# A change to a kernel

A Trainium2 kernel in Tile for eight cores. Each change is traced through the code before it is run; then its result is given, and at the end why.

## The inputs

From the reference program:

~~~python
D_MODEL = 1024
BATCH = 1
SEQ = 512
DEPTH = 1
GDN_HEADS = 8
GDN_HEAD_DIM = 128
GDN_WIDTH = GDN_HEADS * GDN_HEAD_DIM
CONV_WIDTH = 4
GDN_CHUNK = 64
FOX_HEADS = 16
FOX_HEAD_DIM = 64
FOX_WIDTH = FOX_HEADS * FOX_HEAD_DIM
FOX_BLOCK = 128
D_FF = -(-8 * D_MODEL // (3 * 256)) * 256
EPS = 1e-6
IN_SPLITS = (
    GDN_WIDTH, GDN_WIDTH, GDN_WIDTH,
    GDN_WIDTH,
    GDN_HEADS, GDN_HEADS,
    FOX_WIDTH, FOX_WIDTH, FOX_WIDTH,
    FOX_HEADS,
    FOX_WIDTH,
    D_MODEL, D_MODEL,
)
D_IN = sum(IN_SPLITS)
kernel_name = "hybrid_gdn_fox_gated_merge"
_drawn_inputs = setup_float32
def setup_float32(seed: int = 0) -> dict:
    key = jax.random.key(0)
    ks = jax.random.split(key, 20)
    f32 = jnp.float32
    def dense(k, fan_in, fan_out):
        return jax.random.normal(k, (DEPTH, fan_in, fan_out), f32) * fan_in ** -0.5
    def gain(k, n):
        return 1.0 + 0.02 * jax.random.normal(k, (DEPTH, n), f32)
    x = jax.random.normal(ks[0], (BATCH, SEQ, D_MODEL), f32)
    dt = jnp.exp(jax.random.uniform(ks[5], (DEPTH, GDN_HEADS), f32,
                                    minval=np.log(1e-3), maxval=np.log(1e-1)))
    return {
        "x": x,
        "norm_mix_w": gain(ks[1], D_MODEL),
        "w_in": dense(ks[2], D_MODEL, D_IN),
        "conv_w": jax.random.normal(ks[3], (DEPTH, CONV_WIDTH, 3 * GDN_WIDTH), f32) * CONV_WIDTH ** -0.5,
        "a_log": jnp.log(jax.random.uniform(ks[4], (DEPTH, GDN_HEADS), f32, minval=1.0, maxval=16.0)),
        "dt_bias": dt + jnp.log(-jnp.expm1(-dt)),
        "gdn_norm_w": gain(ks[6], GDN_HEAD_DIM),
        "fox_f_bias": jax.random.uniform(ks[7], (DEPTH, FOX_HEADS), f32, minval=1.0, maxval=4.0),
        "w_branch_a": dense(ks[8], GDN_WIDTH, D_MODEL),
        "w_branch_b": dense(ks[9], FOX_WIDTH, D_MODEL),
        "w_out": dense(ks[10], D_MODEL, D_MODEL),
        "norm_ffn_w": gain(ks[11], D_MODEL),
        "w_gate": dense(ks[12], D_MODEL, D_FF),
        "w_up": dense(ks[13], D_MODEL, D_FF),
        "w_down": dense(ks[14], D_FF, D_MODEL),
        "norm_final_w": 1.0 + 0.02 * jax.random.normal(ks[15], (D_MODEL,), f32),
    }
def setup_float32(seed=0):
    import zlib
    import numpy as np
    out = dict(_drawn_inputs(seed))
    spreads = {}
    factors = {'norm_mix_w': 4.354, 'gdn_norm_w': 8.0, 'norm_ffn_w': 13.378, 'norm_final_w': 8.189}
    for name, (base, spread) in spreads.items():
        noise = np.random.default_rng([zlib.crc32(name.encode()), seed]).standard_normal(out[name].shape)
        drawn = base * np.exp(spread * noise) if base else spread * noise
        out[name] = __import__('jax').numpy.asarray(drawn.astype(out[name].dtype))
    for name, factor in factors.items():
        out[name] = (out[name] * factor).astype(out[name].dtype)
    return out
def setup_inputs():
    return {k: jnp.asarray(v).astype(jnp.bfloat16) for k, v in setup_float32(0).items()}
~~~

## The kernel

This version passes the check below. Parts that the changes do not touch are left out, as marked.

~~~python
import numpy as np
import ml_dtypes
from concourse import mybir, bass
AF = mybir.ActivationFunctionType
OP = mybir.AluOpType
BF = mybir.dt.bfloat16
F32 = mybir.dt.float32
AX = ("core_a", "core_b", "hbm")
GRP = [list(range(8))]
def input_shard_spec():
    return {
        "w_gate": (None, None, AX),
        "w_up": (None, None, AX),
        "w_down": (None, AX, None),
        "a_log": (None, AX),
        "dt_bias": (None, AX),
        "fox_f_bias": (None, AX),
    }
def _consts():
    i = np.arange(128)
    ident = np.eye(128)
    triu = (i[:, None] <= i[None, :]).astype(np.float32)
# ... lines 23 to 31 left out
def kernel(tc, ins, outs):
# ... lines 33 to 36 left out
    V, A, PE, G = nc.vector, nc.scalar, nc.tensor, nc.gpsimd
# ... lines 38 to 41 left out
    def mm(o, l, r, start, stop, tr=False):
        return PE.matmul(o, l, r, start=start, stop=stop, skip_group_check=True, is_transpose=tr or None)
    def act(o, i, f, **k):
        return A.activation(o, i, f, **k)
    def table(name):
        A.preload_act_table_set(name)
    NLE, EXP = "natural_log_exp_and_others", "exp_and_others"
    ET = mybir.EngineType
    with tc.sbuf_pool(name="sb", bufs=1) as sb, tc.psum_pool(name="ps", bufs=1) as ps, \
            tc.manual_schedule(engines={ET.PE, ET.Activation, nc.vector.engine, nc.sync.engine}):
        def T(shape, dt, name, tag=None, bufs=None):
            tag = tag or SHARE.get(name)
            if tag is None:
                return sb.tile(shape, dt, name=name)
            return sb.tile(shape, dt, name=name, tag=tag, bufs=bufs or 1)
        SHARE = {}
# ... lines 58 to 68 left out
        def P(tag, shape, dt=F32):
            _n[0] += 1
            return ps.tile(shape, dt, name=f"{tag}{_n[0]}", tag=tag, bufs={"tu": 2, "w": 1, "y": 2, "x": 3}[tag])
# ... lines 72 to 95 left out
        def keep_warm(n):
            for _ in range(n):
                mm(warm[:], zero[:, 0:128], zero[:], True, True)
# ... lines 99 to 120 left out
        def load_w(name, off):
            t = T([128, 8, 128], BF, "w_" + name)
            nc.sync.dma_start(out=t[:], in_=w[:, bass.ds(pid * 128 + off, 128)].rearrange("(k p) c -> p k c", p=128))
            ws[name] = t
# ... lines 125 to 147 left out
        TRIU, SL, CM = big[:, 0, :], big[:, 1, :], big[:, 2, :]
        MASK = [big[:, 3 + i, :] for i in range(7)]
# ... lines 150 to 159 left out
        V.tensor_copy(cols[:, 0:8], pcl[:, 0:8])
        def flat(t):
            return t[:].rearrange("p a b -> p (a b)")
        def bcol(c, k, n=128):
            return c.unsqueeze(2).to_broadcast([128, k, n])
        pkh = [P("y", [128, 2, 128]) for _ in range(2)]
        def k_tile(i):
            for k in range(8):
                mm(pkh[i // 2][:, i % 2, :], ws["k"][:, k, :], xnT[i][:, k, :], i % 2 == 0 and k == 0, k == 7)
        dgs = []
        def x_scale(i):
            junk = T([128, 1024], BF, f"junk{i}")
            if i == 1:
                V.tensor_tensor_reduce(junk[:], xt[i][:], xt[i][:], 1.0, 0.0, OP.mult, OP.add, accum_out=ssx[:, i:i + 1])
            else:
                act(junk[:], xt[i][:], AF.Square, accum_out=ssx[:, i:i + 1])
            act(lnx[:, i:i + 1], ssx[:, i:i + 1], AF.Ln, scale=1.0 / 1024, bias=eps[:, 0:1])
            act(rsx[:, i:i + 1], lnx[:, i:i + 1], AF.Exp, scale=-0.5)
        def x_diag(i):
            dg = T([128, 128], BF, f"dg{i}", "dg", 2)
            V.tensor_scalar(dg[:], ident[:], rsx[:, i:i + 1], None, OP.mult)
            dgs.append(dg)
        def x_tr(i):
            pts = [P("x" if i % 2 == 0 else "tu", [128, 4, 128]) for _ in range(2)]
            for hh in range(2):
                for k in range(4):
                    mm(pts[hh][:, k, :], xt[i][:, (4 * hh + k) * 128:(4 * hh + k + 1) * 128], dgs[i][:], k == 0, True)
            return pts
        def x_ev(i, pts, hh, on_act):
            if on_act:
                for k in range(4):
                    act(xnT[i][:, 4 * hh + k, :], pts[hh][:, k, :], AF.Copy, scale=nmw[:, 4 * hh + k:4 * hh + k + 1])
            else:
                V.tensor_tensor(xnT[i][:, 4 * hh:4 * hh + 4, :], pts[hh][:], bcol(nmw[:, 4 * hh:4 * hh + 4], 4), OP.mult)
# ... lines 194 to 201 left out
        def g_tile(i):
            for k in range(8):
                mm(pg[:, i, :], xnT[i][:, k, :], w4[:, k, :], i == 0 and k == 0, k == 7)
# ... lines 205 to 230 left out
        p3 = x_tr(3)
        A.copy(pads["k"][:, 3:259], flat(pkh[0]))
        x_ev(3, p3, 0, False)
        x_ev(3, p3, 1, True)
        V.tensor_scalar(coef[:, 0:1], coef[:, 0:1], -1.0, None, OP.mult)
        pg = P("w", [128, 4, 4])
        k_tile(2)
# ... lines 238 to 243 left out
        id2 = T([128, 128], BF, "id2")
        G.tensor_scalar(id2[:], ident[:], 2.0, None, OP.mult)
        hgw = T([128, 1], F32, "hgw")
        G.tensor_scalar(hgw[:], gnw, 0.5, None, OP.mult)
        hnfw = T([128, 8], F32, "hnfw")
        G.tensor_scalar(hnfw[:], nfw, 0.5, None, OP.mult)
        fq = [T([128, 512], BF, f"fq{h}") for h in range(2)]
        G.memset(fq[0][64:128, :], 0.0)
        G.memset(fq[1][0:64, :], 0.0)
        VV = [T([128, 4, 128], BF, f"V{h}") for h in range(2)]
        G.memset(VV[0][:, :, 64:128], 0.0)
# ... lines 255 to 257 left out
        def proj_chunks(name, p, swap=False):
            for i in range(4):
                for k in range(8):
                    l, r = (xnT[i][:, k, :], ws[name][:, k, :]) if swap else (ws[name][:, k, :], xnT[i][:, k, :])
                    mm(p[:, i, :], l, r, i == 0 and k == 0, k == 7)
                if i < 3:
                    yield 0.55
# ... lines 265 to 271 left out
        nbr2 = T([128, 4], F32, "nbr2")
        rk = T([128, 4], F32, "rk")
        lt = T([128, 4, 128], BF, "lt")
        Uf = []
        q2k = {}
        def gates():
            g_tile(3)
            zt = T([128, 4, 4], F32, "zt")
            na = T([128, 4, 4], F32, "na")
            V.tensor_tensor(zt[:], pg[:], bias4[:].unsqueeze(1).to_broadcast([128, 4, 4]), OP.add)
            V.scalar_tensor_tensor(flat(na), flat(zt), -1.0, flat(zt), OP.mult, OP.min)
            act(na[:], na[:], AF.Exp)
            act(na[:], na[:], AF.Ln, bias=1.0)
            V.tensor_tensor(zt[:], zt[:], sgn[:], OP.mult)
            V.scalar_tensor_tensor(flat(zt), flat(zt), 0.0, flat(na), OP.max, OP.add)
            V.tensor_tensor(gt[:], zt[:], coef[:].unsqueeze(1).to_broadcast([128, 4, 4]), OP.mult)
            table(EXP)
            act(beta[:], gt[:, :, 1], AF.Exp)
            G.tensor_copy(ghl[:, 0, :, :], gt[:].rearrange("p n j -> p j n"))
            G.tensor_tensor(ghl[:, 1, :, :], gt[:].rearrange("p n j -> p j n"), ghl[:, 0, :, :], OP.subtract)
            V.tensor_tensor(gtri[:], TRIU.unsqueeze(1).to_broadcast([128, 4, 128]), bcol(gt[:, :, 0], 4), OP.mult)
        def gdn():
            k2 = T([128, 4, 128], BF, "c2_k")
            sqk = T([128, 4, 128], BF, "sqk")
            c2["k"] = k2
            th = T([128, 512], BF, "th_k")
            pad = pads["k"]
            V.tensor_copy(pad[:, 259:515], flat(pkh[1]))
            gates()
            pcs = []
            def kconv(h):
                pc = P("tu", [128, 2, 128])
                for j in range(4):
                    mm(flat(pc), diag[:, 4 + j, :], pad[:, 256 * h + j:256 * h + j + 256], j == 0, j == 3)
                pcs.append(pc)
            kconv(0)
            yield 0.3
# ... lines 309 to 313 left out
            for h in range(2):
                act(th[:, 256 * h:256 * h + 256], flat(pcs[h]), AF.Tanh, scale=0.5)
            act(dT[:], pd[:], AF.Exp)
            for h in range(2):
                sl = slice(256 * h, 256 * h + 256)
                V.scalar_tensor_tensor(flat(k2)[:, sl], th[:, sl], 1.0, flat(pcs[h]), OP.add, OP.mult)
                V.tensor_tensor(flat(sqk)[:, sl], flat(k2)[:, sl], flat(k2)[:, sl], OP.mult)
            pcol = P("y", [128, 5, 4])
            for i in range(2):
# ... lines 323 to 327 left out
                for s in (1, 2, 3):
                    mm(pcol[:, 3:5, s:4], ones[:], gf[:, :, 0:4 - s], False, i == 1 and s == 3)
            act(ecol[:], pcol[:, 0:3, :], AF.Exp)
            negc = T([128, 8], F32, "negc")
            act(negc[:].rearrange("p (h n) -> p h n", h=2), pcol[:, 3:5, :], AF.Copy, scale=-1.0)
            nc.sync.dma_start(out=cdram[:].rearrange("m p -> p m"), in_=negc[:], allow_slow_non_contiguous=True)
            for h in range(2):
                nc.sync.dma_start(out=cb[h][:], in_=cdram[4 * h:4 * h + 4, :].rearrange("(o m) p -> o (m p)", o=1).partition_broadcast(128))
            load_w("ma", 8224)
            load_w("mb", 9248)
            for h in range(2):
                nc.sync.dma_start(out=xm[32 * h:32 * h + 32, :], in_=x[bass.ds(pid * 32 + 256 * h, 32), :])
# ... lines 340 to 346 left out
            for f in range(3):
                n = 128 if f < 2 else 96
                nc.sync.dma_start(out=wd[0:n, f, :], in_=ins["w_down"][0][f * 128:f * 128 + n, :])
            yield 1.2
# ... lines 351 to 354 left out
            for n in range(4):
                mm(pG[:, n, :], k2[:, n, :], k2[:, n, :], n == 0, True)
            V.tensor_scalar(sk[:], pss[:], 4e-6, None, OP.add)
            V.reciprocal(r2[:], sk[:])
            V.scalar_tensor_tensor(nbr2[:], r2[:], -1.0, beta[:], OP.mult, OP.mult)
            G.tensor_tensor(rk[:], sk[:], half4[:], OP.pow)
            yield 0.6
            L = [None] + [T([128, 4, 128], BF, f"L{lv}") for lv in range(1, 7)]
            TUs = [[T([128, 4, 128], BF, f"tu{g}_{i}") for i in range(2)] for g in range(2)]
            idb = ident[:].unsqueeze(1).to_broadcast([128, 2, 128])
            for g in range(2):
# ... lines 366 to 369 left out
                V.tensor_tensor(U1, lt[:, gs, :], MASK[0].unsqueeze(1).to_broadcast([128, 2, 128]), OP.mult)
                V.tensor_tensor(U1, U1, idb, OP.add)
                for lv in (1, 2):
                    V.tensor_tensor(L[lv][:, gs, :], lt[:, gs, :], MASK[lv].unsqueeze(1).to_broadcast([128, 2, 128]), OP.mult)
# ... lines 374 to 376 left out
            TU = [P("tu", [128, 4, 128]) for _ in range(2)]
            for g in range(2):
                for c in range(2):
                    mm(TU[g][:, c, :], TUs[g][0][:, 2 + c, :], ident[:], c == 0, False)
                mm(TU[g][:, 2:4, :], ident[:], TUs[g][0][:, 2:4, :], False, False)
                (A.copy if g == 0 else V.tensor_copy)(TUs[g][0][:, 0:2, :], TU[g][:, 0:2, :])
                yield FILL
            for lv in range(1, 7):
                last = lv == 6
                Ys = [None, None]
                def ystage(g):
                    cur = TUs[g][(lv - 1) % 2]
                    pY = P("y", [128, 2, 128])
                    for c in range(2):
                        mm(pY[:, c, :], L[lv][:, 2 * g + c, :], cur[:, c, :], c == 0, True)
                    Y = T([128, 2, 128], BF, f"Y{lv}_{g}", f"Y{g}", 2)
                    (V.tensor_copy if g == 0 else A.copy)(Y[:], pY[:])
                    Ys[g] = Y
                def tstage(g):
                    cur, nxt, Y = TUs[g][(lv - 1) % 2], TUs[g][lv % 2], Ys[g]
                    for c in range(2):
                        if not last:
                            mm(TU[g][:, c, :], cur[:, 2 + c, :], Y[:, c, :], False, True)
                        mm(TU[g][:, 2 + c, :], Y[:, c, :], cur[:, 2 + c, :], False, True)
                    o = 2 if last else 0
                    (A.copy if g == 0 else V.tensor_copy)(nxt[:, o:4, :], TU[g][:, o:4, :])
                for st in (ystage, tstage):
                    for g in range(2):
                        st(g)
                        yield FILL
            Uf.extend(TUs[n // 2][0][:, 2 + n % 2, :] for n in range(4))
        FILL = 0.8
        hrinv = T([128, 4], F32, "hrinv")
        br = T([128, 4], F32, "br")
        esr = T([128, 4], F32, "esr")
        egb = T([128, 4, 128], BF, "egb")
        qe = T([128, 4, 128], BF, "qe")
        vk = T([128, 4, 2, 128], BF, "vk")
        kq = T([128, 4, 2, 128], BF, "kq")
        dTm = T([128, 4, 128], BF, "dTm")
        sq_q = T([128, 512], BF, "sq_q")
        zz = T([128, 512], BF, "zz")
        live = {}
        done = set()
        def proj(name, swap=False):
            def g():
                p = live[name] = P("x", [128, 4, 128])
                yield from proj_chunks(name, p, swap)
                yield 0.55
            return g
        def pad_ev(name):
            return lambda: A.copy(pads[name][:, 3:], flat(live[name]))
        def conv(s, name):
            def g():
                pc = live["c" + name] = P("x", [128, 512])
                for j in range(4):
                    mm(pc[:], diag[:, s * 4 + j, :], pads[name][:, j:j + 512], j == 0, j == 3)
                yield 1.05
            return g
        def conv_ev(name):
            def f():
                pc = live["c" + name]
                th = T([128, 512], BF, "th_" + name)
                act(th[:], pc[:], AF.Tanh, scale=0.5)
                o = c2[name] = T([128, 4, 128], BF, "c2_" + name)
                V.scalar_tensor_tensor(flat(o), th[:], 1.0, pc[:], OP.add, OP.mult)
            return f
        def trans(nm):
            def g():
                p = live["t" + nm] = P("w", [128, 4, 128], BF)
                for n in range(4):
                    mm(p[:, n, :], c2[nm][:, n, :], ident[:], True, True, tr=True)
                yield 0.27
            return g
        def pk_ev():
            V.scalar_tensor_tensor(hrinv[:], sk[:], 0.5, rk[:], OP.mult, OP.mult)
            V.tensor_tensor(br[:], beta[:], rk[:], OP.mult)
            V.tensor_tensor(esr[:], ecol[:, 1, :], rk[:], OP.mult)
            G.tensor_tensor(dTm[:], dT[:], TRIU.unsqueeze(1).to_broadcast([128, 4, 128]), OP.mult)
            V.tensor_tensor(vk[:, :, 1, :], live["tk"][:], bcol(ecol[:, 0, :], 4), OP.mult)
            V.tensor_tensor(kq[:, :, 0, :], live["tk"][:], bcol(esr[:], 4), OP.mult)
        def pv_ev():
            V.tensor_tensor(vk[:, :, 0, :], live["tv"][:], bcol(hrinv[:], 4), OP.mult)
            done.add("v")
        def pe():
            p = live["e"] = P("w", [128, 4, 128])
            mm(p[:], ones[:], gtri[:], True, True)
            yield 0.27
        def pe_ev():
            act(egb[:], live["e"][:], AF.Exp)
            G.tensor_tensor(qe[:], c2["q"][:], egb[:], OP.mult)
            G.tensor_tensor(sq_q[:], flat(c2["q"]), flat(c2["q"]), OP.mult)
            done.add("e")
        def pqk():
            p = live["qk"] = P("w", [128, 4, 128])
            for n in range(4):
                mm(p[:, n, :], c2["k"][:, n, :], c2["q"][:, n, :], n == 0, True)
            yield 0.27
        def pqk_ev():
            for n in range(4):
                V.scalar_tensor_tensor(kq[:, n, 1, :], live["qk"][:, n, :], rk[:, n:n + 1], dTm[:, n, :], OP.mult, OP.mult)
            done.add("qk")
        fkT = T([128, 512], BF, "fkT")
        def fk_ev():
            A.copy(fkT[:], flat(live["fk"]))
        def fq_ev():
            p = live["fq"]
            act(fq[0][0:64, :], flat(p)[0:64], AF.Copy, scale=0.125)
            act(fq[1][64:128, :], flat(p)[64:128], AF.Copy, scale=0.125)
        def fv_ev():
            p = live["fv"]
            for h in range(2):
                A.copy(VV[h][:, :, 64 * h:64 * h + 64], p[:, :, 64 * h:64 * h + 64])
        def z_ev():
            p = live["z"]
            thz = T([128, 512], BF, "thz")
            act(thz[:], flat(p), AF.Tanh, scale=0.5)
            V.scalar_tensor_tensor(zz[:], thz[:], 1.0, flat(p), OP.add, OP.mult)
            done.add("z")
        def fo_ev():
            tho = live["tho"] = T([128, 512], BF, "tho")
            act(tho[:], flat(live["fo"]), AF.Tanh, scale=0.5)
        pkb = T([128, 8, 2, 64], BF, "pkb")
        pkm = T([128, 8, 64], BF, "pkm")
        pka = T([128, 8, 64], BF, "pka")
        def ma_ev():
            act(pkb[:, :, 1, :].rearrange("p s (h f) -> p h s f", h=2), flat(live["ma"]).rearrange("p (h s f) -> p h s f", h=2, s=8), AF.Tanh, scale=0.5)
            table(NLE)
        def mb_ev():
            V.tensor_copy(pkm[:].rearrange("p s (h f) -> p h s f", h=2), flat(live["mb"]).rearrange("p (h s f) -> p h s f", h=2, s=8))
        def pipe(items):
            pend = None
            for it in items:
                g, ev = it if isinstance(it, tuple) else (it, None)
                first = True
                for c in g():
                    if first and pend:
                        pend()
                        pend = None
                    first = False
                    yield c
                pend = ev
            if pend:
                pend()
        nmx = T([128, 2, 4], F32, "nmx")
        sm = T([128, 2, 4], F32, "sm")
        rsm = T([128, 2, 4], F32, "rsm")
        PT = T([128, 2, 4, 512], BF, "PT")
        pms = {}
        def fS(n):
            W = 128 * (n + 1)
            def g():
                if W <= 256:
                    st = P("x", [128, 2, 256])
                for h in range(2):
                    s = st[:, h, :] if W <= 256 else P("x", [128, 512])[:]
                    live["s", h] = s
                    mm(s[:, 0:W], fq[h][:, n * 128:n * 128 + 128], fkT[:, 0:W], h == 0 or W > 256, False)
                    mm(s[:, n * 128:W], ident[:], CM, False, True)
                yield 0.3 + 0.135 * n
            def ev():
                for h in range(2):
                    s = live["s", h]
                    so = T([128, 512], F32, f"so{h}{n}", "so", 2)
                    V.tensor_tensor_reduce(so[:, 0:W], s[:, 0:W], cb[h][:, 0:W], -1.0, 1e30, OP.add, OP.min, accum_out=nmx[:, h, n:n + 1])
                    Pm = pms[h] = T([128, 512], BF, f"P{h}{n}", "Pm", 3)
                    act(Pm[:, 0:W], so[:, 0:W], AF.Exp, scale=-1.0, bias=nmx[:, h, n:n + 1], accum_out=sm[:, h, n:n + 1])
                for h in range(2):
                    V.reciprocal(rsm[:, h, n:n + 1], sm[:, h, n:n + 1])
                    V.tensor_scalar(pms[h][:, 0:W], pms[h][:, 0:W], rsm[:, h, n:n + 1], 0.5, OP.mult, OP.mult)
            return g, ev
        def fP(n):
            W = 128 * (n + 1)
            def g():
                pp = live["pp"] = P("w", [128, 2, 4, 128], BF)
                for h in range(2):
                    for m in range(n + 1):
                        mm(pp[:, h, m, :], pms[h][:, m * 128:m * 128 + 128], ident[:], True, True, tr=True)
                yield 0.14 * (n + 1)
            def ev():
                A.copy(PT[:, :, 0:n + 1, n * 128:n * 128 + 128], live["pp"][:, :, 0:n + 1, :])
            return g, ev
        def fV(half):
            q0 = 256 * half
            def g():
                pob = live["pob", half] = P("x", [128, 256])
                todo = [(h, m) for m in range(2 * half + 2) for h in range(2)]
                for i, (h, m) in enumerate(todo):
                    lo = max(q0, 128 * m)
                    mm(pob[:, lo - q0:256], VV[h][:, m, :], PT[:, h, m, lo:q0 + 256], i == 0, i == len(todo) - 1)
                yield 0.4 + 0.4 * half
            def ev():
                V.scalar_tensor_tensor(pkb[:, :, 0, 32 * half:32 * half + 32], live["tho"][:, q0:q0 + 256].rearrange("p (s f) -> p s f", s=8), 1.0,
                                       live["pob", half][:].rearrange("p (s f) -> p s f", s=8), OP.add, OP.mult)
            return g, ev
        uw = T([128, 4, 2, 128], BF, "uw")
        at = T([128, 4, 128], BF, "at")
        ct = T([128, 4, 128], BF, "ct")
        S = [None] + [T([128, 128], BF, f"S{i}") for i in (1, 2, 3)]
        oa = [pka[:, :, 32 * h:32 * h + 32] for h in range(2)]
        def gdn_uw(half):
            yield from gate("v")
            n0 = 2 * half
            for c in range(2):
                pu = P("tu", [128, 2, 128])
                mm(pu[:], Uf[n0 + c], vk[:, n0 + c, :, :], True, True)
                if c == 0:
                    V.tensor_scalar(uw[:, n0, :, :], pu[:], br[:, n0:n0 + 1], None, OP.mult)
                else:
                    act(uw[:, n0 + 1, :, :], pu[:], AF.Copy, scale=br[:, n0 + 1:n0 + 2])
            yield 0.3
        def gate(*names):
            while not all(n in done for n in names):
                yield 0.5
        tails = {}
        def gdn_tail_a():
            yield from gate("e", "qk", "z")
            pS = P("tu", [128, 3, 128])
            pac = P("tu", [128, 2, 2, 128])
            poa = [P("w", [128, 2, 128]), P("y", [128, 2, 128])]
            pac3 = P("y", [128, 128])
            for n in (1, 2):
                mm(pac[:, n - 1, :, :], uw[:, n, 1, :], kq[:, n, :, :], n == 1, True)
            mm(pac3[:], uw[:, 3, 1, :], kq[:, 3, 1, :], True, True)
            for n in range(3):
                mm(pS[:, n, :], kq[:, n, 0, :], uw[:, n, 0, :], n == 0, n == 0)
            for n in (1, 2):
                V.scalar_tensor_tensor(at[:, n, :], ident[:], ecol[:, 2, n:n + 1], pac[:, n - 1, 0, :], OP.mult, OP.subtract)
                if n == 1:
                    A.copy(S[1][:], pS[:, 0, :])
            for n in (1, 2):
                V.tensor_tensor(ct[:, n, :], qe[:, n, :], pac[:, n - 1, 1, :], OP.subtract)
            V.tensor_tensor(ct[:, 3, :], qe[:, 3, :], pac3[:], OP.subtract)
            for n in range(4):
                mm(poa[n // 2][:, n % 2, :], uw[:, n, 0, :], kq[:, n, 1, :], n % 2 == 0, n == 0)
            yield 0.5
            sq_o = [T([128, 256], BF, f"sq_o{h}") for h in range(2)]
            og = [T([128, 256], BF, f"og{h}") for h in range(2)]
            def out(h):
                lo = 256 * h
                act(sq_o[h][:], flat(poa[h]), AF.Square)
                V.scalar_tensor_tensor(og[h][:], flat(poa[h]), hgw[:], zz[:, lo:lo + 256], OP.mult, OP.mult)
                tails[h] = sq_o[h], og[h]
            for n in (1, 2):
                mm(pS[:, n, :], at[:, n, :], S[n][:], False, True)
                A.copy(S[n + 1][:], pS[:, n, :])
                mm(poa[n // 2][:, n % 2, :], S[n][:], ct[:, n, :], False, True)
                if n == 1:
                    out(0)
                yield 0.5
            mm(poa[1][:, 1, :], S[3][:], ct[:, 3, :], False, True)
            out(1)
            yield 0.5
        def gdn_tail_b():
            rso = [T([128, 256], F32, f"rso{h}") for h in range(2)]
            rsb = [T([128, 256], BF, f"rsb{h}") for h in range(2)]
            for half in range(2):
                lo = 256 * half
                prs = P("x", [128, 256])
                mm(prs[:], cqq[:], sq_q[:, lo:lo + 256], True, False)
                mm(prs[:], ones128[:], tails[half][0][:], False, True)
                act(rso[half][:], prs[:], AF.Ln, bias=eps[:, 1:2])
            for half in range(2):
                act(rsb[half][:], rso[half][:], AF.Exp, scale=-0.5)
                V.tensor_tensor(oa[half], tails[half][1][:].rearrange("p (s f) -> p s f", s=8), rsb[half][:].rearrange("p (s f) -> p s f", s=8), OP.mult)
        def drain(*gens):
            gens = list(gens)
            while gens:
                for g in list(gens):
                    try:
                        next(g)
                    except StopIteration:
                        gens.remove(g)
        def seq(*gens):
            for g in gens:
                yield from g
        def par(*gens):
            gens = list(gens)
            while gens:
                for g in list(gens):
                    try:
                        yield next(g)
                    except StopIteration:
                        gens.remove(g)
        def weave(main, fill):
            t = 0.0
            for dt_ in main:
                t += dt_
                while t > 0:
                    c = next(fill, None)
                    if c is None:
                        t = 0.0
                        break
                    t -= c
# ... lines 671 to 673 left out
        HT = [[T([128, 8, 128], BF, f"HT{h}{b}") for b in range(2)] for h in range(2)]
        rb = [T([128, 8, 32], F32, f"rb{h}") for h in range(2)]
        h1 = [T([128, 8, 32], BF, f"h1{h}") for h in range(2)]
        def bcast(cc, i, dst, src, kind):
            kw = {"rearrange": "R p S f -> S p R f"} if kind == "a2a" else {"repeat": "R p f -> S p R f"}
            inc = cc.remote_dma_broadcast_einops(dst, src, remote_sem=cc.sems[i], **kw)
            cc.wait_inc(cc.sems[i], inc, acquire=[dst])
        def ymm(p, W_, r, start):
            for mt in range(8):
                for k in range(8):
                    mm(p[:, mt, :], W_[:, k, mt * 128:mt * 128 + 128], r(k), start and mt == 0 and k == 0, k == 7)
                if mt % 2:
                    yield 0.4
        def yphase(cc):
            pyb = P("x", [128, 8, 64])
            eg = T([128, 8, 64], BF, "eg")
            table(EXP)
            act(eg[:], em[:], AF.Tanh, scale=0.5)
            table(NLE)
            p0 = [P("y", [128, 4, 32]) for _ in range(2)]
            p1 = P("x", [128, 8, 32])
            php = [lambda mt: p0[mt // 4][:, mt % 4, :], lambda mt: p1[:, mt, :]]
            for h in range(2):
                for mt in range(8):
                    mm(php[h](mt), xm[:, mt * 128:mt * 128 + 128], id2[:, 32 * h:32 * h + 32], mt == 0 or h == 0 and mt == 4, False)
            yield from ymm(pyb, wb, lambda k: eb[:, k, 0, :], True)
            yb2 = T([128, 8, 64], BF, "yb2")
            V.scalar_tensor_tensor(yb2[:], eg[:], 1.0, pyb[:], OP.add, OP.mult)
            pya = [P("tu", [128, 4, 64]) for _ in range(2)]
            ya2 = T([128, 8, 64], BF, "ya2")
            y2 = T([128, 8, 64], BF, "y2")
            for b in range(2):
                for m in range(4):
                    for k in range(8):
                        mm(pya[b][:, m, :], wa[:, k, (4 * b + m) * 128:(4 * b + m + 1) * 128], ea[:, k, :], m == 0 and k == 0, k == 7)
                kb = slice(4 * b, 4 * b + 4)
                V.scalar_tensor_tensor(ya2[:, kb, :], eb[:, kb, 1, :], 1.0, pya[b][:], OP.add, OP.mult)
                V.tensor_tensor(y2[:, kb, :], ya2[:, kb, :], yb2[:, kb, :], OP.add)
                yield 1.1
            h1w = [T([128, 8, 32], BF, f"h1w{h}") for h in range(2)]
            sqh = [T([128, 8, 32], BF, f"sqh{h}") for h in range(2)]
            rh = [T([128, 32], F32, f"rh{h}") for h in range(2)]
            def stats(h):
                prh = P(("w", "x")[h], [128, 32])
                for mt in range(8):
                    mm(prh[:], ones1k[:], sqh[h][:, mt, :], mt == 0, mt == 7)
                act(rh[h][:], prh[:], AF.Ln, bias=eps[:, 0:1])
                act(rh[h][:], rh[h][:], AF.Exp, scale=-0.5)
                bcast(cc, 5 + 3 * h, rb[h][:], rh[h][:], "ag")
            def wo_mm(h, b, mts):
                for mt in mts:
                    for k in range(4 * b, 4 * b + 4):
                        mm(php[h](mt), wo[:, k, mt * 128:mt * 128 + 128], y2[:, k, 32 * h:32 * h + 32], False, k == 7)
            wo_mm(0, 0, range(8))
            for g in range(2):
# ... lines 729 to 731 left out
                bcast(cc, 3 + g, HT[0][g][:], h1w[0][:, ks, :].rearrange("p k t -> p (k t)"), "ag")
                act(sqh[0][:, ks, :], p0[g][:], AF.Square, scale=0.5)
                act(h1[0][:, ks, :], p0[g][:], AF.Copy, scale=0.5)
            wo_mm(1, 0, range(8))
            stats(0)
            wo_mm(1, 1, range(8))
            V.tensor_tensor(h1w[1][:], p1[:], bcol(hnfw[:], 8, 32), OP.mult)
            for g in range(2):
                bcast(cc, 6 + g, HT[1][g][:], h1w[1][:, 4 * g:4 * g + 4, :].rearrange("p k t -> p (k t)"), "ag")
            act(sqh[1][:], p1[:], AF.Square, scale=0.5)
            act(h1[1][:], p1[:], AF.Copy, scale=0.5)
            yield 0.1
            stats(1)
        def keep_warm_y(n):
            wt = P("x", [128, 512])
            for _ in range(n):
                mm(wt[:], zero[:, 0:128], zero[:], True, True)
        aT = {}
        def ffn_f(half, f):
            pg = P("y", [128, 256])
            pu = P("tu", [128, 256])
            rbf = flat(rb[half])
            for p, W_ in ((pg, wg), (pu, wu)):
                for k in range(8):
# ... lines 756 to 758 left out
                if p is pg:
# ... lines 760 to 763 left out
                    V.tensor_tensor(g[:], pg[:], rbf, OP.mult)
                    act(tg[:], g[:], AF.Tanh, scale=0.5)
                    g2 = T([128, 256], BF, f"g2{half}{f}", "g2", 2)
                    V.tensor_tensor(g2[:], g[:], rbf, OP.mult)
                    V.scalar_tensor_tensor(gr[:], tg[:], 1.0, g2[:], OP.add, OP.mult)
                    yield 0.5
            af = T([128, 256], BF, f"a{half}{f}")
# ... lines 771 to 777 left out
        def down1(cc, s0):
            for tp in range(2):
                dn = T([128, 8, 8, 16], BF, f"dn1{tp}")
                p = [P("x", [128, 4, 128]) for _ in range(2)]
                def part(b, fs):
                    for f in fs:
                        r = aT[1, f][:].rearrange("p (s t) -> p s t", s=8)[:, :, 16 * tp:16 * tp + 16]
                        for m in range(4):
                            mt = 4 * b + m
                            mm(p[b][:, m, :], wd[:, f, mt * 128:mt * 128 + 128], r, f == 0 and m == 0, f == 2)
                def evac(b):
                    o = dn[:, :, 4 * b:4 * b + 4, :].rearrange("p s m t -> p m s t")
                    i = p[b][:].rearrange("p m (s t) -> p m s t", s=8)
                    if b == 0:
                        V.tensor_scalar(o, i, 0.5, None, OP.mult)
                    else:
                        act(o, i, AF.Copy, scale=0.5)
                part(0, (0, 1))
                part(1, (0, 1))
# ... lines 797 to 802 left out
        def down(half, cc, s0):
            for j in range(2):
                dn = T([128, 8, 4, 32], BF, f"dn{half}{j}")
                for qq in range(2):
                    p = P("x", [128, 2, 256])
                    for f in range(3):
                        for c in range(2):
                            mt = 2 * (2 * qq + c) + j
                            mm(p[:, c, :], wd[:, f, mt * 128:mt * 128 + 128], aT[half, f][:], f == 0 and c == 0, f == 2)
                    o = dn[:, :, 2 * qq:2 * qq + 2, :].rearrange("p s q t -> p q s t")
                    i = p[:].rearrange("p q (s t) -> p q s t", s=8)
                    if qq == 0:
                        V.tensor_scalar(o, i, 0.5, None, OP.mult)
                    else:
                        act(o, i, AF.Copy, scale=0.5)
                    yield 0.8
                bcast(cc, s0 + j, rd[half][j][:], dn[:].rearrange("p s q t -> p s (q t)"), "a2a")
        nlb = nlw.rearrange("p (q j) -> p j q", j=2)
        def gather0(cc, s0, fw):
            pf = P("x", [128, 2, 128], BF)
            for j in range(2):
                mm(pf[:, j, :], fw[:, j, :, :].rearrange("p t q -> p (t q)"), ident[:], True, True, tr=True)
            fo_ = T([128, 2, 128], BF, "fo_0")
            V.tensor_copy(fo_[:], pf[:])
            bcast(cc, s0, fall[0], flat(fo_), "ag")
        def final0(cc, s0):
            a4 = T([128, 4, 128], F32, "a4")
# ... lines 830 to 832 left out
            h1j = h1[0][:].rearrange("p (q j) f -> p j q f", j=2)
            G.tensor_tensor(a4[:], rd[0][0][:, 0:4, :], rd[0][0][:, 4:8, :], OP.add)
            G.tensor_tensor(a4[:, 0:2, :], a4[:, 0:2, :], a4[:, 2:4, :], OP.add)
            G.tensor_tensor(rs[:].rearrange("p q t -> p (q t)"), a4[:, 0, :], a4[:, 1, :], OP.add)
            G.tensor_tensor(rs[:], rs[:], h1j[:, 0, :, :], OP.add)
            G.tensor_tensor(fw1[:, 0, :, :], rs[:], bcol(nlb[:, 0, :], 4, 32), OP.mult)
            yield 1.0
# ... lines 840 to 852 left out
            rf = T([128, 32], F32, "rf0")
            act(rf[:], prf[:], AF.Ln, bias=eps[:, 0:1])
            act(rf[:], rf[:], AF.Exp, scale=-0.5)
            fw = T([128, 2, 32, 4], BF, "fw0")
            for j in range(2):
# ... lines 858 to 861 left out
        def final1(cc, s0):
            sc = {}
            def red(tp):
                fn = P(("w", "y")[tp], [128, 8, 16])
                mm(fn[:], ident[:], h1[1][:, :, 16 * tp:16 * tp + 16], True, False)
                for R in range(8):
                    mm(fn[:], ident[:], rd[1][tp][:, R, :], False, R == 7)
                sqf = T([128, 8, 16], BF, f"sqf1{tp}")
                act(sqf[:], fn[:], AF.Square)
                fw1 = T([128, 8, 16], F32, f"fw11{tp}")
                V.tensor_tensor(fw1[:], fn[:], bcol(nlw, 8, 16), OP.mult)
                sc[tp] = sqf, fw1
            def norm(tp):
                sqf, fw1 = sc[tp]
                prf = P("tu", [128, 16])
                for mt in range(8):
                    mm(prf[:], ones1k[:], sqf[:, mt, :], mt == 0, mt == 7)
                rf = T([128, 16], F32, f"rf1{tp}")
                act(rf[:], prf[:], AF.Ln, bias=eps[:, 0:1])
                act(rf[:], rf[:], AF.Exp, scale=-0.5)
                fw = T([128, 2, 16, 4], BF, f"fw1{tp}")
                V.tensor_tensor(fw[:].rearrange("p j t q -> p q j t"), fw1[:].rearrange("p (q j) t -> p q j t", j=2),
                                rf[:].unsqueeze(1).unsqueeze(1).to_broadcast([128, 4, 2, 16]), OP.mult)
                sc[tp] = fw
            def emit(tp):
                pf = P("x", [64, 2, 128], BF)
                for j in range(2):
                    mm(pf[:, j, :], sc[tp][:, j, :, :].rearrange("p t q -> p (t q)"), ident[:], True, True, tr=True)
                fo_ = T([64, 2, 128], BF, f"fo_1{tp}")
                V.tensor_copy(fo_[:], pf[:])
                bcast(cc, s0 + tp, fall[1][tp], flat(fo_), "ag")
            red(0)
            norm(0)
            red(1)
            emit(0)
            norm(1)
            emit(1)
            scr = T([1, 1], BF, "scr")
            nc.sync.dma_start(out=scr[:], in_=rd[1][1][0:1, 7, 0:1])
            o0 = out[0:256, :].rearrange("(r t) (q f) -> (t q) r f", t=32, q=4)
            o = out[256:512, :].rearrange("(r u t) (q f) -> u (t q) r f", u=2, t=16, q=4)
            nc.sync.dma_start(out=o0[:, 0:4, :], in_=fall[0][:, 0:4, :])
            nc.sync.dma_start(out=o[0], in_=fall[1][0])
            nc.sync.dma_start(out=o0[:, 4:8, :], in_=fall[0][:, 4:8, :])
            nc.sync.dma_start(out=o[1], in_=fall[1][1])
        k_tile(3)
        fill = pipe([(proj("fk"), fk_ev), (proj("v"), pad_ev("v")), (trans("k"), pk_ev), (proj("q"), pad_ev("q")), (conv(2, "v"), conv_ev("v")),
                     (proj("fq"), fq_ev), (conv(0, "q"), conv_ev("q")), fS(0), (proj("z"), z_ev), (trans("v"), pv_ev), fS(1), fP(0),
                     (proj("fo"), fo_ev), (pe, pe_ev), fS(2), fP(1), (proj("ma"), ma_ev), (pqk, pqk_ev), fS(3), fP(2),
                     (proj("fv", True), fv_ev)])
        weave(gdn(), fill)
        drain(fill)
        fill = pipe([fP(3), fV(0), fV(1), (proj("mb"), mb_ev)])
        weave(seq(gdn_uw(0), gdn_uw(1), gdn_tail_a()), fill)
        drain(fill)
        with tc.collective(replica_groups=GRP, sems=9,
                           shared_outs=[eb[:].rearrange("p a b c -> p a (b c)"), em[:], ea[:], ] + [t[:] for t in HT[0] + HT[1] + rb]) as cc:
            bcast(cc, 0, eb[:].rearrange("p a b c -> p a (b c)"), pkb[:].rearrange("p a b c -> p a (b c)"), "a2a")
            bcast(cc, 1, em[:], pkm[:], "a2a")
            gdn_tail_b()
            bcast(cc, 2, ea[:], pka[:], "a2a")
            yp = yphase(cc)
            for t in yp:
                if t == 0.1:
                    break
            f00 = ffn_f(0, 0)
            next(f00)
            next(f00)
            drain(yp)
        table(EXP)
        with tc.collective(replica_groups=GRP, sems=7,
                           shared_outs=[t[:] for t in rd[0] + rd[1]] + [fall[0]] + fall[1]) as cc:
            drain(seq(f00, ffn_f(0, 1), ffn_f(0, 2)))
            f10 = ffn_f(1, 0)
            weave(down(0, cc, 0), f10)
            fl = final0(cc, 4)
            next(fl)
            drain(seq(f10, ffn_f(1, 1)))
            f12 = ffn_f(1, 2)
            next(f12)
            next(fl)
            next(f12)
            next(f12)
            next(fl)
            drain(f12)
            table(NLE)
            d1 = down1(cc, 2)
            next(d1)
            next(d1)
            next(fl)
            drain(d1)
            drain(fl)
            final1(cc, 5)
~~~

## The check

Each version is built for the chip and then run in the instruction-level simulator with its race detector on. The run must end, and the outputs must be finite and agree with the reference within bounds. A version can fail by a data race, a semaphore race, a deadlock, NaN or inf, wrong values, a read of memory that it has not written, or a refusal by the build. The simulator fills memory that was never written with NaN and refuses most reads of bytes that still belong to an earlier tile. Tile gives a tile its slot at its first write; tiles of one tag take their slots in the order in which the code first writes them, while other ready work may be reordered; a deadlock over slots is found when the kernel is built.

## Change 1, to the kernel above

~~~diff
--- before.py
+++ after.py
@@ -434,13 +434,13 @@
                 yield 1.05
             return g
         def conv_ev(name):
-            def f():
-                pc = live["c" + name]
-                th = T([128, 512], BF, "th_" + name)
-                act(th[:], pc[:], AF.Tanh, scale=0.5)
+            th = T([128, 512], BF, "th_" + name)
+            def s1():
+                act(th[:], live["c" + name][:], AF.Tanh, scale=0.5)
+            def s2():
                 o = c2[name] = T([128, 4, 128], BF, "c2_" + name)
-                V.scalar_tensor_tensor(flat(o), th[:], 1.0, pc[:], OP.add, OP.mult)
-            return f
+                V.scalar_tensor_tensor(flat(o), th[:], 1.0, live["c" + name][:], OP.add, OP.mult)
+            return s1, s2
         def trans(nm):
             def g():
                 p = live["t" + nm] = P("w", [128, 4, 128], BF)
@@ -454,6 +454,7 @@
             V.tensor_tensor(esr[:], ecol[:, 1, :], rk[:], OP.mult)
             G.tensor_tensor(dTm[:], dT[:], TRIU.unsqueeze(1).to_broadcast([128, 4, 128]), OP.mult)
             V.tensor_tensor(vk[:, :, 1, :], live["tk"][:], bcol(ecol[:, 0, :], 4), OP.mult)
+        def pk_ev2():
             V.tensor_tensor(kq[:, :, 0, :], live["tk"][:], bcol(esr[:], 4), OP.mult)
         def pv_ev():
             V.tensor_tensor(vk[:, :, 0, :], live["tv"][:], bcol(hrinv[:], 4), OP.mult)
@@ -472,10 +473,13 @@
             for n in range(4):
                 mm(p[:, n, :], c2["k"][:, n, :], c2["q"][:, n, :], n == 0, True)
             yield 0.27
-        def pqk_ev():
-            for n in range(4):
-                V.scalar_tensor_tensor(kq[:, n, 1, :], live["qk"][:, n, :], rk[:, n:n + 1], dTm[:, n, :], OP.mult, OP.mult)
-            done.add("qk")
+        def pqk_ev(ns):
+            def f():
+                for n in ns:
+                    V.scalar_tensor_tensor(kq[:, n, 1, :], live["qk"][:, n, :], rk[:, n:n + 1], dTm[:, n, :], OP.mult, OP.mult)
+                if 3 in ns:
+                    done.add("qk")
+            return f
         fkT = T([128, 512], BF, "fkT")
         def fk_ev():
             A.copy(fkT[:], flat(live["fk"]))
@@ -488,10 +492,10 @@
             for h in range(2):
                 A.copy(VV[h][:, :, 64 * h:64 * h + 64], p[:, :, 64 * h:64 * h + 64])
         def z_ev():
-            p = live["z"]
-            thz = T([128, 512], BF, "thz")
-            act(thz[:], flat(p), AF.Tanh, scale=0.5)
-            V.scalar_tensor_tensor(zz[:], thz[:], 1.0, flat(p), OP.add, OP.mult)
+            live["thz"] = T([128, 512], BF, "thz")
+            act(live["thz"][:], flat(live["z"]), AF.Tanh, scale=0.5)
+        def z_ev2():
+            V.scalar_tensor_tensor(zz[:], live["thz"][:], 1.0, flat(live["z"]), OP.add, OP.mult)
             done.add("z")
         def fo_ev():
             tho = live["tho"] = T([128, 512], BF, "tho")
@@ -505,19 +509,21 @@
         def mb_ev():
             V.tensor_copy(pkm[:].rearrange("p s (h f) -> p h s f", h=2), flat(live["mb"]).rearrange("p (h s f) -> p h s f", h=2, s=8))
         def pipe(items):
-            pend = None
+            pend = []
             for it in items:
-                g, ev = it if isinstance(it, tuple) else (it, None)
-                first = True
+                g, *evs = it
                 for c in g():
-                    if first and pend:
-                        pend()
-                        pend = None
-                    first = False
+                    for e in list(pend):
+                        e.pop(0)()
+                        if not e:
+                            pend.remove(e)
                     yield c
-                pend = ev
-            if pend:
-                pend()
+                pend.append(evs)
+            while pend:
+                for e in list(pend):
+                    e.pop(0)()
+                    if not e:
+                        pend.remove(e)
         nmx = T([128, 2, 4], F32, "nmx")
         sm = T([128, 2, 4], F32, "sm")
         rsm = T([128, 2, 4], F32, "rsm")
@@ -534,28 +540,36 @@
                     mm(s[:, 0:W], fq[h][:, n * 128:n * 128 + 128], fkT[:, 0:W], h == 0 or W > 256, False)
                     mm(s[:, n * 128:W], ident[:], CM, False, True)
                 yield 0.3 + 0.135 * n
-            def ev():
+            sos = {}
+            def s1():
                 for h in range(2):
                     s = live["s", h]
-                    so = T([128, 512], F32, f"so{h}{n}", "so", 2)
+                    so = sos[h] = T([128, 512], F32, f"so{h}{n}", "so", 2)
                     V.tensor_tensor_reduce(so[:, 0:W], s[:, 0:W], cb[h][:, 0:W], -1.0, 1e30, OP.add, OP.min, accum_out=nmx[:, h, n:n + 1])
+            def s2():
+                for h in range(2):
                     Pm = pms[h] = T([128, 512], BF, f"P{h}{n}", "Pm", 3)
-                    act(Pm[:, 0:W], so[:, 0:W], AF.Exp, scale=-1.0, bias=nmx[:, h, n:n + 1], accum_out=sm[:, h, n:n + 1])
+                    act(Pm[:, 0:W], sos[h][:, 0:W], AF.Exp, scale=-1.0, bias=nmx[:, h, n:n + 1], accum_out=sm[:, h, n:n + 1])
+            def s3():
                 for h in range(2):
                     V.reciprocal(rsm[:, h, n:n + 1], sm[:, h, n:n + 1])
                     V.tensor_scalar(pms[h][:, 0:W], pms[h][:, 0:W], rsm[:, h, n:n + 1], 0.5, OP.mult, OP.mult)
-            return g, ev
+                done.add(("P", n))
+            return g, s1, s2, s3
         def fP(n):
             W = 128 * (n + 1)
             def g():
+                assert ("P", n) in done
                 pp = live["pp"] = P("w", [128, 2, 4, 128], BF)
                 for h in range(2):
                     for m in range(n + 1):
                         mm(pp[:, h, m, :], pms[h][:, m * 128:m * 128 + 128], ident[:], True, True, tr=True)
                 yield 0.14 * (n + 1)
+            def cp(h):
+                A.copy(PT[:, h, 0:n + 1, n * 128:n * 128 + 128], live["pp"][:, h, 0:n + 1, :])
             def ev():
                 A.copy(PT[:, :, 0:n + 1, n * 128:n * 128 + 128], live["pp"][:, :, 0:n + 1, :])
-            return g, ev
+            return (g, ev) if n < 3 else (g, lambda: cp(0), lambda: cp(1))
         def fV(half):
             q0 = 256 * half
             def g():
@@ -905,9 +919,9 @@
             nc.sync.dma_start(out=o0[:, 4:8, :], in_=fall[0][:, 4:8, :])
             nc.sync.dma_start(out=o[1], in_=fall[1][1])
         k_tile(3)
-        fill = pipe([(proj("fk"), fk_ev), (proj("v"), pad_ev("v")), (trans("k"), pk_ev), (proj("q"), pad_ev("q")), (conv(2, "v"), conv_ev("v")),
-                     (proj("fq"), fq_ev), (conv(0, "q"), conv_ev("q")), fS(0), (proj("z"), z_ev), (trans("v"), pv_ev), fS(1), fP(0),
-                     (proj("fo"), fo_ev), (pe, pe_ev), fS(2), fP(1), (proj("ma"), ma_ev), (pqk, pqk_ev), fS(3), fP(2),
+        fill = pipe([(proj("fk"), fk_ev), (proj("v"), pad_ev("v")), (trans("k"), pk_ev, pk_ev2), (proj("q"), pad_ev("q")), (conv(2, "v"), *conv_ev("v")),
+                     (proj("fq"), fq_ev), (conv(0, "q"), *conv_ev("q")), fS(0), (proj("z"), z_ev, z_ev2), (trans("v"), pv_ev), fS(1), fP(0),
+                     (proj("fo"), fo_ev), (pe, pe_ev), fS(2), fP(1), (proj("ma"), ma_ev), (pqk, pqk_ev((0, 1)), pqk_ev((2, 3))), fS(3), fP(2),
                      (proj("fv", True), fv_ev)])
         weave(gdn(), fill)
         drain(fill)
~~~

### Trace

1. The hunks in order.
   - `conv_ev`: tile `th_v`/`th_q` is made at call time. The Tanh (s1) is split from the product (s2), which still reads the PSUM tag "x" conv tile.
   - `pk_ev`: the `kq[:, :, 0, :]` product moves to `pk_ev2`. It reads `live["tk"]`, PSUM tag "w", bufs 1.
   - `pqk_ev(ns)`: the four products over `live["qk"]` (tag "w") are split (0,1) and (2,3).
   - `z_ev`: Tanh and product split, with `live["thz"]` passed between them.
   - `pipe`: a list of pending stage lists. Each yield of a later item runs one stage of each.
   - `fS`: three stages; tags "so" (2), "Pm" (3), `pms`, `nmx`, `sm`, and a `("P", n)` marker in `done`.
   - `fP`: an assert. For n = 3 the copy to `PT` is split by head into two stages.
   - The item list of the first pipe is rewritten to unpack stages. The second pipe's list is not touched.

2. The rule of `pipe`. In `for c in g():` the body of `g` up to its yield is traced first, then `for e in list(pend): e.pop(0)()` runs one stage of each pending list. A `proj` item yields four times (`if i < 3: yield 0.55` three times, then `yield 0.55`). `conv`, `trans`, `fS`, `fP`, `fV`, `pe` and `pqk` yield once. A two-stage item followed by a single-yield item therefore has only its first stage traced when the item after that begins its matmuls.

3. First trips. "fk" has nothing pending. "v" yield 1 runs `fk_ev`. `trans("k")` yields once: pad "v". `proj("q")` yield 1 runs `pk_ev`, yield 2 `pk_ev2`. `esr` is written in `pk_ev`, before `pk_ev2` reads it, and the next "w" tile after tk is `trans("v")`, later. Nothing is displaced there.

4. Convolutions. `conv(2,"v")` yields once: pad "q". `proj("fq")` yields run s1 and s2 of v, so `c2["v"]` exists before `trans("v")`. `conv(0,"q")` matmuls follow pad "q"; its yield runs `fq_ev`. `fS(0)` reads `fq` and `fkT` after both evictions; its yield runs s1 of q. `proj("z")` yield 1 runs s2 of q and s1 of fS(0). At that point tag "x" holds cq, fS0 and z, which is three tiles in three slots. `th` is first written in s1, so creating it early claims nothing. Closed.

5. Softmax, n = 0 and 1. z yields 2 and 3 run s2 and s3 of fS(0), marking ("P",0). `trans("v")` runs `z_ev`; `fS(1)` runs `z_ev2` and `pv_ev`. While fS(1) writes its "x" tile, z is still held, and fS0 has been read, so slots suffice. `fP(0)` passes its assert, and `pms` still names n = 0 because s2 of fS(1) has not run. Its yield runs s1 of fS(1). `proj("fo")` yields run s2 with the fP(0) copy, then s3. Stage s1 writes both "so" tiles before s2 reads either, and the tag has two slots; the n = 0 readers are already traced. No fault.

6. Later trips. `pe`: `fo_ev`. `fS(2)`: `pe_ev`. `fP(1)`: s1 of fS(2). `proj("ma")`: s2 with the fP(1) copy, then s3, marking ("P",2). `pqk`: `ma_ev`. `fS(3)`: products 0 and 1 of `pqk_ev`. `fP(2)`: its transposes are traced, then products 2 and 3 and s1 of fS(3). "fv": s2 with the fP(2) copy, then s3, marking ("P",3).

7. Does `fP(2)` deadlock over tag "w"? Its tile `pp` wants the single slot while products 2 and 3 still read `live["qk"]`, later in trace order. PE then waits for those two VectorE products. They read `rk`, `dTm` and `qk`, all produced by earlier-traced work, and no VectorE line stands between the transposes and them. The wait runs PE to VectorE only; nothing in those products needs `pp`. No cycle appears in the printed lines.

8. The marker `done.add(("P", n))` is a tuple in a set whose other members are strings; `gate` tests only its own names. "qk" is added only with `3 in ns`, after all four products. `thz` is written by `z_ev` before `z_ev2` reads it.

9. Second pipe: `fill = pipe([fP(3), fV(0), fV(1), (proj("mb"), mb_ev)])`. `fP(3)` traces its transposes with nothing pending and then leaves [cp(0), cp(1)]. `fV(0)` traces its matmuls; at its one yield `cp(0)` runs, and [cp(1)] stays, joined by [fV(0) ev]. Next `fV(1)`'s body is traced before any further stage. Is `cp(1)` in time?

10. `fV(1)`: q0 = 256, `todo` has m = 0..3 for both heads. The moving operand is `PT[:, h, m, lo:q0 + 256]`, with lo = 256 for m = 0, 1, 2 and 384 for m = 3. For h = 1 this covers columns 384:512 of m = 0..3. The writer under that name is `A.copy(PT[:, h, 0:n + 1, n * 128:n * 128 + 128], ...)` with n = 3, h = 1, that is `cp(1)`. It is popped only at `fV(1)`'s yield, after all eight matmuls. Copies of n = 0, 1, 2 write columns 0:384 only.

11. Can another line cover it? Before the change the one `ev` of `fP(3)` ran at `fV(0)`'s yield and wrote both heads. Now head 0 alone is written there. Tile derives dependences from trace order, so the reads come first and `cp(1)` is held behind them as a write after read. The weave with `gdn_uw` and `gdn_tail_a` does not alter order inside `pipe`, and no printed line there writes `PT`. `fV(0)` itself reads columns 0:256, all written.

12. Consequence. Matmuls of head 1 for query columns 384:512 read `PT` bytes nobody has written, or a former occupant's if `SHARE` (lines left out) gives `PT` a tag. Either way the operand is not this tile's data. The result enters `live["pob", 1]`, then `pkb`, and the broadcast. Ordered accesses make this no race.

13. Weighing. The "w" handover in step 7 closes by a one-way wait. The `cp(1)` read in step 10 occurs on every schedule, since the PE reads precede the only write in trace order. NaN in outputs would be its effect if the read were let through; the expected first failure is the read of unwritten `PT` bytes.

Verdict before the run: it reads memory that it has not written, or goes out of bounds (chance of passing: 3 in 100).

### Result

The version deadlocked.

~~~text
concourse.bass_interp.DeadlockException: Deadlock detected!
Tile w66_1147 (needed by I-1162, InstMatmult from kernel.py::43) is waiting for a slot of tag 'w' of pool 'ps' (bufs=1); all of that tag's slots are held by w60_1124.
If the tiles on a line above must be live at the same time, raise bufs= for their tag or give some of them another tag.
Core 0, ins I-1163, InstMatmult from kernel.py::43 deadlocked waiting for instruction I-1162, InstMatmult from kernel.py::43 to start in instruction I-1163
Core 0, ins I-1164, InstMatmult from kernel.py::43 deadlocked waiting for instruction I-1163, InstMatmult from kernel.py::43 to start in instruction I-1164
Core 0, ins I-1173, InstMatmult from kernel.py::43 deadlocked waiting for instruction I-1172, InstMatmult from concourse/kernels/
~~~

## Trying a fix

Step 10 of the trace already found the line: `cp(1)` is traced only after `fV(1)`'s matmuls. The build meets the slot first. Counted from the second weave, w60_1124 is `pp` of `fP(3)`, 61 to 65 are two `pu`, `pob`, `pS` and `pac`, and w66_1147 is `poa[0]`, whose PE matmul precedes those of `fV(1)`.

~~~diff
--- before.py
+++ after.py
@@ -570,5 +570,5 @@
             def ev():
                 A.copy(PT[:, :, 0:n + 1, n * 128:n * 128 + 128], live["pp"][:, :, 0:n + 1, :])
-            return (g, ev) if n < 3 else (g, lambda: cp(0), lambda: cp(1))
+            return (g, ev) if n < 3 else (g, lambda: (cp(0), cp(1)))
         def fV(half):
             q0 = 256 * half
~~~

Both head copies now run in one stage at `fV(0)`'s yield, ahead of `poa[0]` and `fV(1)`, so they free the "w" slot and fill `PT` in time. They stay two copies, and the other stages stay split. The earlier handover from `qk` to `fP(2)` got past this build and waits one way only. The remaining risk is in left-out lines: a slot shared through `SHARE` whose lifetime the later stages lengthened. That weighs little. Chance of passing: 88 in 100.

The patched version passed the check.

The run confirms that tracing both copies at `fV(0)`'s yield clears the deadlock and leaves no unwritten read of `PT`; the patched version was not run on a chip. It cures the fault. The copies stay separate by head, but the patch gives up spreading them over two trips of `pipe`. The other staged evictions remain, including `pqk_ev` before `fP(2)`, and passed together with the patch. No further place needs mending.

## Why change 1 failed

The first matmul into `poa[0]` needs the one "w" slot, which `pp` of `fP(3)` keeps until its last reader, `cp(1)`. `cp(1)` overwrites bytes of `PT` that `fV(1)`'s matmuls read earlier in the trace, so it waits for them. Those matmuls are traced after the first one into `poa[0]` on the manually scheduled PE queue, so they wait for it. That closes the cycle.

The yields fix this order. `fP(3)` leaves t = -0.26 and `gdn_uw(1)` lifts it to 0.04. `fV(0)` lowers it to -0.36, so `gdn_tail_a` is traced next, before `fV(1)`.

The rule comes from `"w": 1` and Tile: a slot passes on only after its tile's last reader. Before change 1, the single `ev` at `fV(0)`'s yield protected both places. The second fault's rule is that a read takes only what was written earlier in the trace; the later copy supplies nothing.

On a chip. The build stops while the instructions are being ordered, so no program exists and nothing reaches a chip.

The trace in hindsight. Steps 9 to 11 found the misplaced `cp(1)`, and step 11 even states that it "is held behind them as a write after read". Step 11 then dismissed the weave with "no printed line there writes `PT`". It looked only for writers of `PT` and never asked who takes the slot that `cp(1)` must free. `poa = [P("w", [128, 2, 128]), P("y", [128, 2, 128])]` answers that.

Step 7 asked exactly this question of tag "w", but only for `fP(2)`, where it rightly closed: the two remaining products need nothing later on PE.

Step 13 and the verdict therefore wrongly expected the unwritten read as the first failure, although a build deadlock comes before any read. That read was a real second fault of the failing code, not reached by the run. The patched version does not have it, because both copies precede `fV(1)`.

To carry over. When a PSUM eviction is split so that one stage moves later in a woven trace, look for the next tile that needs its slot, in whichever generator writes it and however many buffers the tag has. Then check whether the delayed stage waits on an instruction queued behind that tile's first write.
